# A change to a kernel

A Trainium2 kernel in Tile. Each change is traced through the code before it is run; then its result is given, and at the end why.

## The inputs

From the reference program:

~~~python
D_MODEL = 1024
BATCH = 1
SEQ = 1024
DEPTH = 2
ATTN_HEADS = 8
ATTN_KV_HEADS = 2
ATTN_HEAD_DIM = D_MODEL // ATTN_HEADS
ATTN_WIDTH = ATTN_HEADS * ATTN_HEAD_DIM
ATTN_KV_WIDTH = ATTN_KV_HEADS * ATTN_HEAD_DIM
ATTN_ROT_DIM = ATTN_HEAD_DIM // 4
IDX_HEADS = 8
IDX_DIM = 64
IDX_ROT_DIM = IDX_DIM // 4
INDEX_TOPK = 256
Q_BLOCK = 128
ROPE_THETA = 500000.0
GDN_HEADS = 8
GDN_DK = 128
GDN_DV = 128
GDN_QK_WIDTH = GDN_HEADS * GDN_DK
GDN_WIDTH = GDN_HEADS * GDN_DV
GDN_QKV_WIDTH = 2 * GDN_QK_WIDTH + GDN_WIDTH
CONV_K = 4
CHUNK = 64
N_BRANCH = 2
NORM_EPS = 1e-6
IN_SPLITS = [
    ATTN_WIDTH,
    ATTN_KV_WIDTH,
    ATTN_KV_WIDTH,
    ATTN_WIDTH,
    IDX_HEADS * IDX_DIM,
    IDX_DIM,
    IDX_HEADS,
    GDN_QKV_WIDTH,
    GDN_WIDTH,
    GDN_HEADS,
    GDN_HEADS,
    N_BRANCH * D_MODEL,
]
IN_COLS = sum(IN_SPLITS)
IN_SPLIT_IDX = [sum(IN_SPLITS[:i + 1]) for i in range(len(IN_SPLITS) - 1)]
kernel_name = "hybrid_dsa_gated_deltanet_parallel"
def setup_inputs(seed: int = 0) -> dict:
    key = jax.random.key(seed)
    ks = jax.random.split(key, 12)
    x = jax.random.normal(ks[0], (BATCH, SEQ, D_MODEL), jnp.float32)
    positions = jnp.broadcast_to(jnp.arange(SEQ, dtype=jnp.int32), (BATCH, SEQ))
    norm_gain = 1.0 + 0.02 * jax.random.normal(ks[1], (DEPTH, D_MODEL), jnp.float32)
    w_in = jax.random.normal(ks[2], (DEPTH, D_MODEL, IN_COLS), jnp.float32) * D_MODEL ** -0.5
    conv_w = jax.random.normal(ks[3], (DEPTH, CONV_K, GDN_QKV_WIDTH), jnp.float32) * CONV_K ** -0.5
    a_log = jnp.log(jax.random.uniform(ks[4], (DEPTH, GDN_HEADS), jnp.float32, 1.0, 16.0))
    dt = jnp.exp(jax.random.uniform(ks[5], (DEPTH, GDN_HEADS), jnp.float32,
                                    math.log(1e-3), math.log(1e-1)))
    dt_bias = dt + jnp.log(-jnp.expm1(-dt))
    gdn_norm_gain = 1.0 + 0.02 * jax.random.normal(ks[6], (DEPTH, GDN_DV), jnp.float32)
    idx_k_gain = 1.0 + 0.02 * jax.random.normal(ks[7], (DEPTH, IDX_DIM), jnp.float32)
    w_out = jax.random.normal(ks[8], (DEPTH, D_MODEL, D_MODEL), jnp.float32) * D_MODEL ** -0.5
    final_gain = 1.0 + 0.02 * jax.random.normal(ks[9], (D_MODEL,), jnp.float32)
    return {"x": x, "positions": positions, "norm_gain": norm_gain, "w_in": w_in,
            "conv_w": conv_w, "a_log": a_log, "dt_bias": dt_bias,
            "gdn_norm_gain": gdn_norm_gain, "idx_k_gain": idx_k_gain,
            "w_out": w_out, "final_gain": final_gain}
def setup_inputs(seed=0):
    import zlib
    import numpy as np
    out = dict(_drawn_inputs(seed))
    spreads = {}
    factors = {'norm_gain': 3.334, 'gdn_norm_gain': 6.059, 'idx_k_gain': 8.0, 'final_gain': 2.848}
    for name, (base, spread) in spreads.items():
        noise = np.random.default_rng([zlib.crc32(name.encode()), seed]).standard_normal(out[name].shape)
        drawn = base * np.exp(spread * noise) if base else spread * noise
        out[name] = __import__('jax').numpy.asarray(drawn.astype(out[name].dtype))
    for name, factor in factors.items():
        out[name] = (out[name] * factor).astype(out[name].dtype)
    return out
~~~

## The kernel

This version passes the check below. Parts that the changes do not touch are left out, as marked.

~~~python
import itertools
import math
from contextlib import ExitStack, contextmanager
import numpy as np
import concourse.bass as bass
import concourse.tile as tile
from concourse import mybir
from concourse._compat import with_exitstack
import concourse._compat as _compat
def _warn_once_fixed(msg, *args, **kwargs):
    kwargs.pop("level", None)
_compat.warn_once_per_call_stack = _warn_once_fixed
_compat.log.warn_once_per_call_stack = _warn_once_fixed
try:
    bass.log.warn_once_per_call_stack = _warn_once_fixed
except Exception:
    pass
F32 = mybir.dt.float32
F32R = mybir.dt.float32r
F16 = mybir.dt.float16
BF16 = mybir.dt.bfloat16
I32 = mybir.dt.int32
AF = mybir.ActivationFunctionType
OP = mybir.AluOpType
AX = mybir.AxisListType
PSUM = bass.MemoryType.PSUM
DRAM = bass.MemoryType.DRAM
P = 128
S = 1024
D = 1024
T = S // P
KT = D // P
HEADS = 8
KVH = 2
GROUP = HEADS // KVH
IDXH = 8
IDXD = 64
TOPK = 256
EPS = 1e-6
THETA = 500000.0
C_Q, C_K, C_V, C_ZA, C_IDX, C_QKVB, C_ZB, C_BETA, C_GA, C_GB = (
    0, 1024, 1280, 1536, 2560, 3144, 6216, 7240, 7256, 8280)
IDXW = 600
BIG = 3.0e38
MASKED = -1.0e30
SEL = list(range(TOPK // P, T))
SEL_STAGES = [([5], [4, 3, 2]), ([7], [6])]
SHARE, SCORE_COST, SEL_COST = 2.0, 1.5, 1.4
GATES = (4, 1, 1, 1, 1)
GATED = (0, HEADS - 1, HEADS)
FIRST = 2
LATER = 1
BETWEEN = 4
WARM = 8
LAG = 2
AHEAD, PLANNED, BEHIND = 1000, 2000, -10
AT_DECAYS, AT_EXP, AT_KEYS, AT_QUERIES, AT_PRODUCTS, AT_ROW, AT_DECAYED, AT_VALUES = (
    76, (126, 130, 134, 138), (100, 106), (142, 147), (151, 155, 159, 163), 152, 184, (204, 210))
AT_SECOND, AT_PAIRS, AT_CHUNKS, AT_NORMS, AT_OUTPUTS = 38, 336, 374, 537, (546, 552)
AT_SQUARES, AT_SUMS, AT_ROOTS, AT_GAINS, AT_SCALED = 187, (458, 537), 550, (541, 545), (610, 616)
STEP_PAIRS, STEP_CHUNKS = 6, 7
def instead(stack, then):
    stack.close()
    then()
    yield 0.0
def ap(t, offset, dims):
    return bass.AP(tensor=t.tensor, offset=t.offset + offset, ap=dims)
def interleave(gens):
    gens = list(gens)
    while gens:
        for g in list(gens):
            try:
                yield next(g)
            except StopIteration:
                gens.remove(g)
class Trunk:
    def __init__(self, ctx, tc, args):
# ... lines 78 to 81 left out
        self.const = ctx.enter_context(tc.tile_pool(name="const", bufs=1))
        self.dram = ctx.enter_context(tc.tile_pool(name="scratch", bufs=1, space=DRAM))
        self.small = ctx.enter_context(tc.tile_pool(name="small", bufs=2))
        self.quads = ctx.enter_context(tc.tile_pool(name="edge", bufs=1)).tile([P, 32], F32, name="edge")
        self.act = ctx.enter_context(tc.tile_pool(name="act", bufs=1))
        self.wp = ctx.enter_context(tc.tile_pool(name="bulk", bufs=1))
        self.tags, self.turn = {}, 0
        self.beside, self.credit = None, 0.0
        self.ahead, self.scored = {}, False
        self.plan, self.count, self.act_last = [], 0, None
        ctx.enter_context(self.banks(acc=(1, 2), tr=(1, 2)))
    @contextmanager
    def banks(self, **tags):
        with self.tc.tile_pool(name="psum", bufs=1, space=PSUM) as pool:
            self.tags.update({k: (pool, *v) for k, v in tags.items()})
            yield
            for k in tags:
                del self.tags[k]
    def bank(self, tag):
        if tag == "acc" and "more" in self.tags:
            self.turn = (self.turn + 1) % 3
            tag = "more" if self.turn == 0 else tag
        pool, n, bufs = self.tags[tag]
        return pool.tile([P, 512 * n], F32, name=tag, bufs=bufs)
    def tr(self):
        return self.bank("tr")
    def rsqrt(self, v, n, y=None, rows=P):
        nc = self.nc
        if y is None:
            y = self.small.tile([P, n], F32, name="rs_y")[:rows]
        t = self.small.tile([P, n], F32, name="rs_t")[:rows]
# ... lines 113 to 120 left out
    def split(self, hi, lo, src):
        self.nc.scalar.copy(hi, src)
        self.nc.vector.tensor_sub(lo, src, hi.bitcast(F32))
    def identity(self):
        nc = self.nc
        self.ident = self.const.tile([P, P], F32, name="ident")
        nc.gpsimd.memset(self.ident, 0.0)
        nc.gpsimd.affine_select(self.ident, self.ident, pattern=[[-1, P]], compare_op=OP.not_equal, fill=1.0,
                                base=0, channel_multiplier=1)
    def warm_up(self):
        pt = self.tr()
        for _ in range(WARM):
            self.nc.tensor.matmul(pt, self.ident, self.ident[:, None, :].to_broadcast([P, 4, P]), start=True, stop=True)
    def constants(self, first):
        nc, c = self.nc, self.const
        self.ones = c.tile([P, P], F32, name="ones")
        nc.gpsimd.memset(self.ones, 1.0)
        def tri(name, fill_in, fill_out, cm, step, base, dtype=F32):
            m = c.tile([P, P], dtype, name=name)
            nc.gpsimd.memset(m, fill_in)
            nc.gpsimd.affine_select(m, m, pattern=[[step, P]], compare_op=OP.is_ge, fill=fill_out, base=base,
                                    channel_multiplier=cm)
            return m
        self.tri_in = tri("tri_in", 1.0, 0.0, -1, 1, 0)
        self.tri_out = tri("tri_out", 1.0, 0.0, 1, -1, -1)
        self.tri_mid = c.tile([P, P], F32, name="tri_mid")
# ... lines 147 to 149 left out
        self.causal01 = c.tile([P, 2 * P], BF16, name="causal01")
# ... lines 151 to 153 left out
        self.xinit = c.tile([P, 8, 32], F32, name="xinit")
# ... lines 155 to 165 left out
        for l in range(self.depth):
            rows = first.tile([P, P], F32, name="rows", bufs=2)
# ... lines 168 to 171 left out
            f = c.tile([P, 97], F32, name=f"feat{l}")
# ... lines 173 to 175 left out
            g = c.tile([P, IDXD], F32, name=f"ig{l}")
            nc.sync.dma_start(out=g, in_=ap(self.idx_gain[l], 0, [[0, P], [1, IDXD]]))
            self.ig.append(g)
            al = c.tile([P, 8], F32, name=f"al{l}")
# ... lines 180 to 183 left out
            db = c.tile([P, 8], F32, name=f"db{l}")
            nc.sync.dma_start(out=db, in_=ap(self.dt_bias[l], 0, [[0, P], [1, 8]]))
            self.dtb.append(db)
    def rope_tables(self):
# ... lines 188 to 193 left out
        self.cos = c.tile([P, T, n], F32, name="cos")
        self.sin = c.tile([P, T, n], F32, name="sin")
        with self.tc.tile_pool(name="rope", bufs=1) as w:
            pos_i = w.tile([P, T], I32, name="pos_i")
            nc.sync.dma_start(out=pos_i, in_=self.positions.rearrange("b (t p) -> p (b t)", p=P))
            pos = w.tile([P, T], F32, name="pos")
            nc.vector.tensor_copy(pos, pos_i)
            inv = w.tile([P, n], F32, name="inv")
            for i, f in enumerate(freqs):
                nc.gpsimd.memset(inv[:, i:i + 1], float(f))
            r = w.tile([P, T, n], F32, name="r")
            nc.vector.tensor_mul(r, pos[:, :, None].to_broadcast([P, T, n]), inv[:, None, :].to_broadcast([P, T, n]))
            k = w.tile([P, T, n], F32, name="k")
# ... lines 207 to 214 left out
            t = w.tile([P, T, n], F32, name="t")
# ... lines 216 to 223 left out
    def rope(self, pool, v, tok, which, heads, eng=None):
# ... lines 225 to 231 left out
        a = pool.tile(shape, F32, name="rope_a", bufs=2)
        b = pool.tile(shape, F32, name="rope_b", bufs=2)
# ... lines 234 to 239 left out
    def make_h(self, pool, xs, gain, ht, ts):
        nc = self.nc
        ssq = self.small.tile([P, len(ts)], F32, name="n_ssq", bufs=4)
        for i, t in enumerate(ts):
            junk = pool.tile([P, D], F32, name="sq_junk", bufs=2)
# ... lines 245 to 247 left out
        for i, t in enumerate(ts):
            hn = pool.tile([P, D], F32, name="hn", bufs=2)
# ... lines 250 to 258 left out
    def tick(self, mm):
        if self.beside is None:
            return
        self.credit += SHARE
        with self.tc.issue_after(mm.ins):
            while self.credit > 0 and self.beside is not None:
                cost = next(self.beside, None)
                if cost is None:
                    self.beside, self.credit = None, 0.0
                else:
                    self.credit -= cost
    def at(self, pos, step):
        self.plan.append((pos, len(self.plan), step))
# ... lines 272 to 284 left out
    def w_tiles(self, srcs, n):
        nc, pool = self.nc, self.wp
        raw = pool.tile([P, 512], F32, name="w_raw", bufs=3)
        for o, w, a in srcs:
            dst = raw[:, o:o + w]
            if len(a.shape) == 3:
                dst = dst.rearrange("p (k c) -> p k c", k=a.shape[1])
            nc.sync.dma_start(out=dst, in_=a)
        hi = pool.tile([P, 512], F32R, name="w_hi", bufs=KT)
        lo = pool.tile([P, 512], F32R, name="w_lo", bufs=KT)
        self.split(hi[:, :n], lo[:, :n], raw[:, :n])
        return hi, lo
    def token_weights(self, w, pieces, now=True):
        def tiles():
            for k in range(KT):
                srcs, o = [], 0
                for c0, width in pieces:
                    srcs.append((o, width, w[k * P:(k + 1) * P, c0:c0 + width]))
                    o += width
                yield self.w_tiles(srcs, o)
        ws, gen = [], tiles()
        if now:
            ws.extend(gen)
        return ws, sum(x[1] for x in pieces), gen
    def proj_tokens(self, weights, act, evac, t0=0, tag=lambda t: "acc", then=None, lead=False):
        nc = self.nc
        ws, n, _ = weights
        order = [(t, k) for t in range(t0, T) for k in range(KT)]
        if then:
            order.sort(key=lambda x: (x[0], x[1]) if x[0] < T - 2 else (T - 2, x[1] + LAG * (x[0] == T - 1)))
        if lead:
            order.sort(key=lambda x: (t0, x[1] + LAG * (x[0] > t0)) if x[0] < t0 + 2 else (t0 + 2, 0))
        acc = {}
        for t, k in order:
            if t not in acc:
                acc[t] = self.bank(tag(t))
            ts = slice(t * P, (t + 1) * P)
            for i, (a, b) in enumerate(((act[0], 0), (act[0], 1), (act[1], 0))):
                mm = nc.tensor.matmul(acc[t][:, :n], a[:, k, ts], ws[k][b][:, :n], start=k == 0 and i == 0,
                                      stop=k == KT - 1 and i == 2)
            if then and t == T - 1:
                then[0].append(next(then[2]))
            if k == KT - 1:
                evac(t, acc.pop(t)[:, :n])
            if k % 4 == 3:
                self.tick(mm)
    def feat_weights(self, w, c0):
        return list(self.feat_tiles(w, c0))
    def feat_tiles(self, w, c0):
        for g in range(2):
            src = w[4 * g * P:4 * (g + 1) * P, c0:c0 + P].rearrange("(k p) c -> p k c", p=P)
            yield self.w_tiles([(0, 512, src)], 512)
    def proj_feat(self, ws, half, act, evac, tag="acc"):
        hs = slice(half * 512, half * 512 + 512)
        acc = self.bank(tag if isinstance(tag, str) else next(tag))[:, :512]
        for k in range(KT):
            cs = slice((k % 4) * P, (k % 4 + 1) * P)
            for i, (a, b) in enumerate(((0, 0), (0, 1), (1, 0))):
                mm = self.nc.tensor.matmul(acc, ws[k // 4][a][:, cs], act[b][:, k, hs], start=k == 0 and i == 0,
                                           stop=k == KT - 1 and i == 2)
                self.count += 1
                if not (k == KT - 1 and i == 2):
                    self.planned(mm.ins)
# ... lines 348 to 352 left out
    def token_phase(self, l, ip, ht, first):
# ... lines 354 to 356 left out
        self.ya = dr.tile([HEADS, P, S], F32, name="ya_gate")
        self.qs = dr.tile([S, D], F32, name="qs")
        self.ks = dr.tile([S, 256], F32, name="ks")
        self.vs = dr.tile([S, 256], F32, name="vs")
        self.masks = {t: dr.tile([P, (t + 1) * P], BF16, name=f"mask{t}") for t in SEL}
        raw = ip.tile([P, T, IDXW], F32, name="idx_raw")
        copy = lambda t, a, o: nc.scalar.copy(raw[:, t, o:o + 300], a)
        def evac(t, a, chunk):
            st = ip.tile([P, 512], F32, name="stage", bufs=3)
            nc.scalar.copy(st, a)
            rows = slice(t * P, (t + 1) * P)
            heads = 4 if chunk < 2 else 2
            v = st[:, :heads * P].rearrange("p (o h d) -> p o h d", o=1, d=P)
            self.rope(ip, v, slice(t, t + 1), self.rope_a, heads, nc.gpsimd)
            if chunk < 2:
                nc.gpsimd.dma_start(out=self.qs[rows, chunk * 512:chunk * 512 + 512], in_=st)
            else:
                nc.gpsimd.dma_start(out=self.ks[rows], in_=st[:, :256])
                nc.gpsimd.dma_start(out=self.vs[rows], in_=st[:, 256:])
        qkv = [self.token_weights(w, [(512 * ch, 512)], False) for ch in range(3)]
        second = self.token_weights(w, [(C_IDX, 300)], False)
        self.proj_tokens(first, ht, lambda t, a: copy(t, a, 300), then=second)
        if l == 0:
            with tc.tile_pool(name="rows", bufs=1) as p:
                self.constants(p)
        self.proj_tokens(second, ht, lambda t, a: copy(t, a, 0), SEL[0], then=qkv[0], lead=True)
        with tc.tile_pool(name="decay", bufs=1) as p:
            self.decays(l, p, raw)
        with tc.tile_pool(name="sel", bufs=1) as p, self.banks(wide=(2, 2)), ExitStack() as scoring:
            ps = scoring.enter_context(tc.tile_pool(name="tok", bufs=1))
            scores = {t: p.tile([P, (t + 1) * P], F32, name=f"scores{t}") for t in SEL}
            select = interleave([self.select(p, i, scores, *st) for i, st in enumerate(SEL_STAGES)])
            def signs():
                self.scored = True
                self.sp = scoring.enter_context(tc.tile_pool(name="signs", bufs=1))
            self.beside = itertools.chain(self.index_scores(l, ps, raw, scores), instead(scoring, signs), select)
            turns = itertools.cycle(("acc", "wide"))
            gates = [itertools.chain(*(self.feat_tiles(w, c + f * P) for f in range(2) for c in (C_ZA, C_GA)))]
            gates = [[], None, gates[0]]
            for ch in range(3):
                self.proj_tokens(qkv[ch], ht, lambda t, a: evac(t, a, ch),
                                 tag=lambda t: next(turns) if self.scored else "acc",
                                 then=qkv[ch + 1] if ch < 2 else gates, lead=ch > 0)
            for f in range(2):
# ... lines 401 to 403 left out
            self.scored = False
            for _ in self.beside or ():
                pass
            self.beside = None
    def decays(self, l, p, raw):
        nc = self.nc
        sm = self.small
        shape = [P, T, 8]
        mk = lambda n: sm.tile(shape, F32, name=n, bufs=1)
        self.beta = mk("beta")
        nc.scalar.activation(self.beta, raw[:, :, 584:592], AF.Exp, scale=-1.0)
        nc.vector.tensor_scalar(self.beta, self.beta, 1.0, None, op0=OP.add)
        nc.vector.reciprocal(self.beta, self.beta)
        z, u, w1, d, q = (p.tile(shape, F32, name=f"sp_{i}") for i in range(5))
        nc.vector.tensor_add(z, raw[:, :, 592:600], self.dtb[l][:, None, :].to_broadcast(shape))
        nc.vector.tensor_scalar(u, z, -1.0, None, op0=OP.mult)
        nc.vector.tensor_tensor(u, u, z, op=OP.min)
# ... lines 421 to 423 left out
        nc.scalar.activation(w1, w1, AF.Ln)
        nc.vector.tensor_scalar(q, d, 2.0 ** -24, None, op0=OP.max)
        nc.vector.reciprocal(q, q)
        nc.vector.tensor_mul(q, q, u)
# ... lines 428 to 431 left out
        g = p.tile(shape, F32, name="g")
        nc.vector.scalar_tensor_tensor(g, z, 0.0, w1, op0=OP.max, op1=OP.add)
        nc.vector.tensor_mul(g, g, self.nexpa[l][:, None, :].to_broadcast(shape))
        g2 = g.rearrange("p t h -> p (t h)")
        pt = self.tr()
        for i, m in enumerate((self.tri_in, self.tri_out, self.tri_mid, self.ones)):
            nc.tensor.matmul(pt[:, 64 * i:64 * i + 64], m, g2, start=True, stop=True)
        self.egc, self.egs, self.ngm, self.egt = mk("egc"), mk("egs"), mk("ngm"), mk("egt")
# ... lines 440 to 447 left out
        row = p.tile([64, 2, P], F32, name="row")
        nc.vector.tensor_copy(row[:, 0], pr[:64, :P])
        nc.scalar.activation(row[:, 1], pr[:64, P:2 * P], AF.Exp)
        self.rows = self.dram.tile([2, T, 8, P], F32, name="rows")
        nc.sync.dma_start(out=self.rows.rearrange("a t h c -> (t h) a c"), in_=row)
    def index_scores(self, l, p, raw, scores):
        nc = self.nc
        shape = [P, T, 8]
        wi = self.small.tile(shape, F32, name="w_idx", bufs=1)
        nc.vector.tensor_scalar(wi, raw[:, :, 576:584], IDXH ** -0.5 * IDXD ** -0.5, None, op0=OP.mult)
        kn2 = p.tile([P, T, 2, IDXD], F32, name="relu", bufs=3)
        kn = kn2[:, :, 0]
        sq = p.tile([P, T, IDXD], F32, name="relu", bufs=3)
        kr = raw[:, :, 512:576]
        nc.vector.tensor_mul(sq, kr, kr)
        ssq = self.small.tile([P, T], F32, name="k_ssq")
# ... lines 464 to 471 left out
        kh = p.tile([P, S], F32R, name="k_hi")
        kl = p.tile([P, S], F32R, name="k_lo")
        for half in range(2):
# ... lines 475 to 479 left out
            self.split(kh[:, hs], kl[:, hs], pt)
        t0 = SEL[0]
        q4 = raw[:, t0:, 0:512].rearrange("p t (h d) -> p t h d", d=IDXD)
        self.rope(p, q4, slice(t0, T), self.rope_i, IDXH)
        def queries(t):
            qh, ql = (p.tile([P, IDXH // 2, P], F32R, name=nm, bufs=2) for nm in ("qi_hi", "qi_lo"))
            pt = self.tr()
            for i in range(IDXH // 2):
                nc.tensor.transpose(pt[:, i * P:(i + 1) * P], raw[:, t, i * P:(i + 1) * P], self.ident)
            self.split(*(a.rearrange("p h t -> p (h t)") for a in (qh, ql)), pt)
            return qh, ql
        later = queries(t0)
        yield SCORE_COST
        for t in SEL:
            qh, ql = later
            n = (t + 1) * P
            sc = scores[t]
            parts = [slice(o, min(o + 512, n)) for o in range(0, n, 512)]
            some = 2 if n <= 512 else 1
            for i in range(0, IDXH // 2, some):
                rel = [p.tile([P, some, n], F32, name="relu", bufs=3) for _ in range(2)]
                ps = [self.bank("wide") for _ in range(2)]
                for u in range(some):
                    for cols in parts:
                        o = slice(512 * u + cols.start, 512 * u + cols.stop)
                        for j, (a, b) in enumerate(((qh, kh), (qh, kl), (ql, kh))):
                            for half in range(2):
                                rows = slice(IDXD * half, IDXD * half + IDXD)
                                nc.tensor.matmul(ps[half][:, o], a[rows, i + u], b[rows, cols], start=j == 0,
                                                 stop=j == 2)
                for half in range(2):
                    if some == 2:
                        nc.scalar.activation(rel[half], ps[half].rearrange("p (u c) -> p u c", u=2)[:, :, :n], AF.Relu)
                    else:
                        nc.scalar.activation(rel[half][:, 0], ps[half][:, :n], AF.Relu)
                for u in range(some):
                    for half in range(2):
# ... lines 517 to 523 left out
                if i + some == 2 and t + 1 < T:
                    later = queries(t + 1)
                yield SCORE_COST * 2 * n * some / S
            nc.vector.tensor_tensor(sc[:, n - P:n], sc[:, n - P:n], self.causal_sel, op=OP.min)
    def select(self, p, which, scores, on_dve, on_act):
        nc = self.nc
        blocks, n_dve = on_dve + on_act, len(on_dve)
        nb = len(blocks)
        sc = [scores[t] for t in blocks]
        mk = lambda n, dt=F32: p.tile([P, 4], dt, name=f"{n}{which}")[:, :nb]
        cnt, tau, dec = mk("t_cnt"), mk("t_tau"), mk("t_dec", I32)
        bits, cand, neg, neg1 = mk("t_bits", I32), mk("t_cand", I32), mk("t_neg", I32), mk("t_neg1", I32)
        f = lambda a, i: a[:, i:i + 1].bitcast(F32)
        def count(i, thr, op):
            junk = p.tile([P, S + 32], F16, name="t_junk", bufs=1)
            nc.vector.tensor_scalar(junk[:, :sc[i].shape[1]], sc[i], thr, 0.0, op0=op, op1=OP.add,
                                    accum_out=cnt[:, i:i + 1])
        for i in range(nb):
            count(i, 0.0, OP.is_ge)
            n = sc[i].shape[1]
            nc.vector.memset(tau[:, i:i + 1], float(n - TOPK if i < n_dve else n - 2 * TOPK))
# ... lines 545 to 547 left out
        nc.vector.tensor_scalar(bits, bits, 1 << 30, None, op0=OP.bitwise_or)
        yield SEL_COST
        for b in range(30, -1, -1):
            for i in range(n_dve, nb):
                n = sc[i].shape[1]
                junk = self.sp.tile([P, S], F16, name="t_sign", bufs=6)
                nc.scalar.activation(junk[:, :n], sc[i], AF.Sign, bias=f(bits, i), scale=-1.0,
                                     accum_out=cnt[:, i:i + 1])
            for i in range(n_dve):
                count(i, f(bits, i), OP.is_lt)
            nc.vector.scalar_tensor_tensor(cand, neg1 if b else neg, max(b - 1, 0), bits, op0=OP.logical_shift_left,
                                           op1=OP.bitwise_xor)
            nc.vector.tensor_tensor(dec, cnt, tau, op=OP.is_gt)
            nc.vector.scalar_tensor_tensor(bits, dec, b, cand, op0=OP.logical_shift_left, op1=OP.bitwise_xor)
            yield SEL_COST
        lo, far = mk("t_lo", I32), mk("t_far", I32)
        nc.vector.tensor_scalar(lo, bits, 0xFFFF, None, op0=OP.bitwise_and)
# ... lines 565 to 577 left out
        nc.vector.tensor_tensor(up, bits, step, op=OP.bitwise_xor)
        yield SEL_COST
        nc.vector.memset(cnt[:, :n_dve], 0.0)
        for i in range(n_dve, nb):
            count(i, f(up, i), OP.is_ge)
        nc.vector.tensor_scalar(dec, cnt, float(TOPK), None, op0=OP.is_ge)
        nc.vector.tensor_scalar(dec, dec, -1.0, None, op0=OP.mult)
        nc.vector.tensor_tensor(dec, dec, step, op=OP.bitwise_and)
        nc.vector.tensor_tensor(bits, bits, dec, op=OP.bitwise_xor)
        yield SEL_COST
        eqs, less = mk("t_eqs"), mk("t_less")
        sg = [None] * nb
        def signs(i):
            sg[i] = self.sp.tile([P, S], F16, name="t_sign", bufs=6)[:, :sc[i].shape[1]]
            nc.scalar.activation(sg[i], sc[i], AF.Sign, bias=f(bits, i), scale=-1.0, accum_out=cnt[:, i:i + 1])
        signs(0)
        for i, t in enumerate(blocks):
            n = (t + 1) * P
            if i + 1 < nb:
                signs(i + 1)
            eq = p.tile([P, S], F16, name="t_eq", bufs=1)[:, :n]
            run = p.tile([P, S + 32], F16, name="t_junk", bufs=1)[:, :n]
# ... lines 600 to 604 left out
            nc.vector.tensor_mul(run, run, eq)
            nc.vector.tensor_tensor(run, run, sg[i], op=OP.max)
            msk = scores[t].bitcast(BF16)[:, :n]
            nc.vector.tensor_scalar(msk, run, 0.0, MASKED, op0=OP.is_gt, op1=OP.mult)
            nc.gpsimd.dma_start(out=self.masks[t], in_=msk)
            yield SEL_COST
    def gated(self, l, ht, cz, cg, tag="acc", dst=None):
        nc = self.nc
        w, p = self.w_in[l], self.wp
        ws = self.ahead.pop(cz, None) or [self.feat_weights(w, c) for c in (cz, cg)]
        for half in range(2):
            b = p.tile([P, 512], F32, name="gate", bufs=2) if dst is None else dst[:, 512 * half:512 * half + 512]
            for i in range(2):
                def evac(hs, acc):
                    th = p.tile([P, 512], F32, name="th", bufs=2)
                    self.act_last = nc.scalar.activation(th, acc, AF.Tanh, scale=0.5).ins
                    nc.vector.scalar_tensor_tensor(b, th, 1.0, b if i else acc, op0=OP.add, op1=OP.mult)
                self.proj_feat(ws[i], half, ht, evac, tag)
            yield b
    def gate_a(self, l, ht, f, tag="acc", then=None, dst=None):
        for _ in self.gate_steps(l, ht, f, tag, then, dst):
            pass
    def gate_steps(self, l, ht, f, tag, then=None, dst=None):
        for half, b in enumerate(self.gated(l, ht, C_ZA + f * P, C_GA + f * P, tag, dst)):
            self.stored = self.nc.sync.dma_start(out=self.ya[f, :, 512 * half:512 * half + 512], in_=b).ins
            if half == 0 and then is not None:
                self.ahead[C_ZA + then * P] = [self.feat_weights(self.w_in[l], c + then * P) for c in (C_ZA, C_GA)]
            yield
    def feature_phase(self, l, ht):
        nc, tc = self.nc, self.tc
        self.yb = self.dram.tile([HEADS, P, S], F32, name="yb")
        self.turn = 0
        with tc.tile_pool(name="early", bufs=1) as pe, tc.tile_pool(name="decays", bufs=1) as pd, \
                tc.tile_pool(name="late", bufs=1) as pl, tc.tile_pool(name="keys", bufs=1) as pk, \
                tc.tile_pool(name="feat", bufs=1) as p, self.banks(ch=(1, 2), oc=(1, 1), more=(1, 1)):
            self.pe, self.pd, self.pk = pe, pd, pk
            self.pl = pl
            XF = pl.tile([P, T, 64], F32, name="xf")
            self.xps = [pe.tile([P, S + 4], F32, name=f"xp{i}") for i in range(2)]
# ... lines 644 to 646 left out
            for h in range(HEADS + 1):
# ... lines 648 to 653 left out
                if h in GATED:
                    i = 1 + GATED.index(h)
                    for f in range(sum(GATES[:i]), sum(GATES[:i + 1])):
                        dst = None if h < HEADS else p.tile([P, S], F32, name="kf", bufs=3)
# ... lines 658 to 687 left out
    def zeros(self, a):
        with self.tc.issue_after(self.behind):
            self.nc.vector.memset(a, 0.0)
    def decays_load(self, p, hd):
        nc, h = self.nc, hd["h"]
        E = hd["H"] = self.pd.tile([P, T, P], F32, name="H", bufs=2)
        with self.tc.issue_after((self.stored, self.taken, self.back)[min(h, 2)]):
            nc.sync.dma_start(out=E, in_=ap(self.rows, h * P, [[0, P], [8 * P, T], [1, P]]))
        masked = nc.gpsimd.affine_select(E, E, pattern=[[0, T], [1, P]], compare_op=OP.is_ge, fill=MASKED, base=0,
                                         channel_multiplier=-1)
        qe = hd["qe"] = self.pe.tile([P, S], F32, name="qe", bufs=1)
        queue, prior = (nc.sync, self.back) if h == 1 else (nc.gpsimd, masked.ins)
        with self.tc.issue_after(prior):
            queue.dma_start(out=qe.rearrange("p (t c) -> p t c", c=P),
                            in_=ap(self.rows, (T * 8 + h) * P, [[0, P], [8 * P, T], [1, P]]))
    def decays_exp(self, hd, first):
        for c in (first, first + 1):
            self.nc.scalar.activation(hd["H"][:, c], hd["H"][:, c], AF.Exp, bias=self.ngm[:, c, hd["h"]:hd["h"] + 1])
    def conv(self, l, p, ht, hd, name, base, bufs):
        nc = self.nc
        feat = self.feat[l]
        dst = hd[name] = p.tile([P, S], F32, name=name, bufs=bufs)
# ... lines 710 to 713 left out
        def evac(hs, acc):
            o = hs.start
            nc.scalar.copy(xp[:, 4 + o:516 + o], acc)
            self.act_last = nc.scalar.activation(dst[:, hs], acc, AF.Copy, scale=cw(3)).ins
# ... lines 718 to 729 left out
    def turned(self, src, half):
        pt = self.tr()
        for i in range(4):
            c = 4 * half + i
            self.nc.tensor.transpose(pt[:, i * P:(i + 1) * P], src[:, c * P:(c + 1) * P], self.ident)
        return pt
    def squares(self, pt, ssq):
        junk = self.wp.tile([P, 512], F32, name="th", bufs=2)
        self.nc.scalar.activation(junk, pt, AF.Square)
        self.nc.vector.tensor_reduce(ssq, junk.rearrange("p (c d) -> p c d", c=4), axis=AX.X, op=OP.add)
    def gdn_keys(self, p, hd, half):
        nc, sm = self.nc, self.small
        h = hd["h"]
        if half == 0:
            hd["kdec"] = self.pk.tile([P, T, P], F32, name="kdec", bufs=2)
            hd["ssq"] = sm.tile([P, 16], F32, name="g_ssq")
# ... lines 746 to 750 left out
        if half == 1:
            mk = lambda n: sm.tile([P, T], F32, name=n)
# ... lines 753 to 760 left out
    def gdn_row(self, p, hd):
        nc, sm = self.nc, self.small
        ptc = self.tr()
        nc.tensor.transpose(ptc[:T, :P], hd["nc"], self.ident)
        crow = sm.tile([T, P], F32, name="g_crow")
        nc.scalar.copy(crow, ptc[:T, :P])
        cscr = self.dram.tile([T * 4, 32], F32, name="cscr", bufs=2)
        nc.sync.dma_start(out=cscr.rearrange("(t b) i -> t (b i)", b=4), in_=crow)
        ccomp = hd["ccomp"] = sm.tile([P, 32], F32, name="g_ccomp")
        for q in range(4):
            nc.sync.dma_start(out=ccomp[32 * q:32 * q + 32], in_=cscr)
    def gdn_queries(self, hd, half):
        if hd["flat"]:
            nc, xq = self.nc, hd["xq"][:, 4:]
            if half == 0:
                nc.vector.transpose(xq, hd["qf"])
                nc.scalar.activation(xq, xq, AF.Square)
            return
        self.squares(self.turned(hd["qf"], half), hd["ssq"][:, 8 + 4 * half:12 + 4 * half])
        if half == 1:
            zq = hd["zq"] = self.small.tile([P, T], F32, name="g_zq")
            self.nc.vector.tensor_scalar(zq, hd["ssq"][:, 8:16], 4 * EPS, P * EPS, op0=OP.add, op1=OP.mult)
    def gdn_sums(self, hd, half):
        nc = self.nc
        a, b = (hd[k].rearrange("p c i -> p (c i)")[:, 512 * half:512 * half + 512] for k in ("A", "kdec"))
        if half == 0:
            hd["ro"] = self.pl.tile([P, 32], F32, name="ro", bufs=2)
        ro = hd["ro"]
        nc.vector.transpose(b, a)
        nc.vector.tensor_reduce(ro[:, 16 * half:16 * half + 16], b.rearrange("p (b d) -> p b d", d=32), axis=AX.X,
                                op=OP.add)
        if half == 1:
            nc.vector.scalar_tensor_tensor(ro, hd["rq"], P * P * EPS, ro, op0=OP.mult, op1=OP.add)
    def gdn_roots(self, hd):
        nc = self.nc
        pt = self.tr()[:32, :32]
        nc.tensor.matmul(pt, hd["ro"], self.quads, start=True, stop=True)
        ms = self.pl.tile([P, 32], F32, name="ms", bufs=1)[:32]
        nc.vector.tensor_scalar(ms, pt, 4 * EPS * P * EPS, None, op0=OP.add)
        rs = self.rsqrt(ms, 32, rows=32)
        row = self.dram.tile([32, 32], F32, name="roots", bufs=2)
        nc.gpsimd.dma_start(out=row, in_=rs)
        nc.gpsimd.dma_start(out=hd["vb"].rearrange("p c i -> p (c i)"), in_=ap(row, 0, [[0, P], [1, S]]))
    def gdn_squares(self, hd):
        hd["rq"] = self.pl.tile([P, 32], F32, name="rq", bufs=2)
        self.nc.vector.tensor_reduce(hd["rq"], hd["xq"][:, 4:].rearrange("p (b d) -> p b d", d=32), axis=AX.X, op=OP.add)
    def gdn_products(self, p, hd, c):
        nc = self.nc
        kf, H = hd["kf"], hd["H"]
        if c == 0:
            hd["A"] = self.pl.tile([P, T, P], F32, name="A", bufs=2)
# ... lines 812 to 820 left out
    def gdn_inverse(self, p, hd):
        with self.tc.high_priority(offset=AHEAD - PLANNED):
            self.inverse_blocks(p, hd["H"], hd["ccomp"])
    def gdn_values(self, p, hd, half):
        nc = self.nc
        if half == 0:
            hd["vb"] = self.pl.tile([P, T, P], F32, name="vb", bufs=2)
        pt = self.turned(hd["vv"], half)
        for i in range(4):
            c = 4 * half + i
            nc.scalar.activation(hd["vb"][:, c], pt[:, i * P:(i + 1) * P], AF.Copy, scale=hd["br"][:, c:c + 1])
    def gdn_chunks(self, p, hd):
# ... lines 833 to 836 left out
        osq = None if flat else sm.tile([P, T], F32, name="g_osq")
        hd["osq"] = osq
        st = None
        for c in range(T):
# ... lines 841 to 843 left out
            else:
                pk = self.bank("ch")[:, :P]
                nc.tensor.matmul(pk, kf[:, cs], st, start=True, stop=True)
                r = self.pl.tile([P, P], F32, name="g_r", bufs=2)
# ... lines 848 to 851 left out
            u = self.pl.tile([P, P], F32, name="g_u", bufs=2)
            nc.scalar.copy(u, pu)
            yield
            if c < T - 1:
                pn = self.bank("ch")[:, :P]
                nc.tensor.matmul(pn, kdec[:, c], u, start=True, stop=True)
                new = self.pl.tile([P, P], F32, name="g_s", bufs=2)
# ... lines 859 to 870 left out
            else:
                junk = self.pl.tile([P, P], F32, name="o_junk", bufs=1)
# ... lines 873 to 875 left out
    def gdn_finish(self, l, p, ht, hd):
# ... lines 877 to 879 left out
        def norms():
            o = hd["vb"]
            ms = self.small.tile([P, T], F32, name="g_ms")
            nc.vector.scalar_tensor_tensor(ms, hd["osq"], 1.0 / P, hd["zq"], op0=OP.mult, op1=OP.add)
            rs = self.rsqrt(ms, T)
            nc.vector.tensor_mul(o, o, rs[:, :, None].to_broadcast([P, T, P]))
        def outputs(half):
            h, b = hd["h"], gates[half]
            pt = self.tr()
            for i in range(4):
                nc.tensor.transpose(pt[:, i * P:(i + 1) * P], hd["vb"][:, 4 * half + i], self.ident)
            self.behind = nc.vector.scalar_tensor_tensor(b, pt, feat[:, 96:97], b, op0=OP.mult, op1=OP.mult).ins
            nc.sync.dma_start(out=self.yb[h, :, 512 * half:512 * half + 512], in_=b)
        def flat(name, half):
            return hd[name].rearrange("p c i -> p (c i)")[:, 512 * half:512 * half + 512]
        def gains(half):
            b = gates[half]
            self.behind = nc.vector.scalar_tensor_tensor(b, flat("vb", half), feat[:, 96:97], b, op0=OP.mult,
                                                         op1=OP.mult).ins
        def scaled(half):
            y = flat("vb", half)
            nc.gpsimd.tensor_mul(y, y, gates[half])
            nc.gpsimd.dma_start(out=self.yb[hd["h"], :, 512 * half:512 * half + 512], in_=y)
# ... lines 903 to 911 left out
    def inverse_blocks(self, p, H, ccomp):
        nc = self.nc
        hs = self.dram.tile([T, 4, 32, 32], F32, name="hscr", bufs=2)
# ... lines 915 to 917 left out
        ln = self.pl.tile([P, 32, 32], F32, name="wide", bufs=1)
# ... lines 919 to 921 left out
        X = self.pl.tile([P, 8, 32], F32, name="xc", bufs=1)
        with self.tc.issue_after(scaled.ins):
            nc.vector.tensor_copy(X, self.xinit)
        for j in range(31):
            n = j // 4 + 1
            tmp = self.pl.tile([P, 8, 32], F32, name="xtmp", bufs=1)
# ... lines 928 to 931 left out
        xs = self.dram.tile([T, 4, 32, 32], F32, name="xscr", bufs=2)
# ... lines 933 to 937 left out
    def inverse_pairs(self, p, hd, XF):
        nc, nc_ = self.nc, hd["nc"]
        XT = H = hd["H"]
# ... lines 941 to 947 left out
        y2 = self.pl.tile([P, T, 32], F32, name="y2", bufs=1)
        pairs = [(slice(32 * b, 32 * b + 32), slice(32 * b + 32, 32 * b + 64)) for b in (0, 2)]
        py = self.bank("ch")
# ... lines 951 to 970 left out
        py = self.bank("ch")
# ... lines 972 to 980 left out
    def attention(self, l, ht, src, dst):
        with self.banks(wide=(1, 3), out=(1, 1)):
            with self.tc.tile_pool(name="rowp", bufs=1) as self.rp, self.tc.tile_pool(name="att", bufs=1) as p:
                mx = self.mixture(l, p, ht)
            return mx, self.out_half(l, mx, src, dst)
    def out_half(self, l, mx, src, dst):
        nc = self.nc
        def evac(t, a):
            rows = slice(t * P, (t + 1) * P)
            x = self.wp.tile([P, 512], F32, name="th", bufs=2)
            nc.gpsimd.dma_start(out=x, in_=src[rows, :512])
            self.halved = nc.vector.tensor_add(x, x, a).ins
            nc.gpsimd.dma_start(out=dst[rows, :512], in_=x)
        rest = self.token_weights(self.w_out[l], [(512, 512)], False)
        self.proj_tokens(self.token_weights(self.w_out[l], [(0, 512)]), mx, evac,
                         tag=lambda t: "out" if t < BETWEEN or t % 3 == 1 else "acc", then=rest)
        return rest
    def mixture(self, l, p, ht):
        nc = self.nc
        kt = [p.tile([P, KVH, S], F32R, name=n) for n in ("kt_hi", "kt_lo")]
        vt = [p.tile([P, T, 256], F32R, name=n) for n in ("vt_hi", "vt_lo")]
        def load(a, g):
            r = self.rp.tile([P, T, P], F32, name="pr", bufs=3)
            nc.sync.dma_start(out=r, in_=a[:, g * P:(g + 1) * P].rearrange("(t p) c -> p t c", p=P))
            return r
        def keys(g):
            raw = load(self.ks, g)
            for half in range(2):
                pt = self.tr()
                for i in range(4):
                    nc.tensor.transpose(pt[:, i * P:(i + 1) * P], raw[:, 4 * half + i], self.ident)
                hs = slice(512 * half, 512 * half + 512)
                self.split(kt[0][:, g, hs], kt[1][:, g, hs], pt)
        def vals(g):
            gs = slice(g * P, g * P + P)
            self.split(vt[0][:, :, gs], vt[1][:, :, gs], load(self.vs, g))
# ... lines 1017 to 1022 left out
        for k in range(-3, len(units)):
# ... lines 1024 to 1038 left out
            if k == LATER:
                for _ in gates:
                    pass
                mx = [self.act.tile([P, KT, S], F32R, name=n) for n in ("hi_t", "lo_t")]
# ... lines 1043 to 1046 left out
    def queries(self, p, t, g):
        nc = self.nc
        n = (t + 1) * P
        ts = slice(t * P, (t + 1) * P)
        heads = slice(GROUP * g, GROUP * g + GROUP)
        if g == 0 and t in SEL:
            self.mask[t] = p.tile([P, S], BF16, name="mask", bufs=2)
            nc.sync.dma_start(out=self.mask[t][:, :n], in_=self.masks[t])
        elif g == 0:
            self.mask[t] = self.causal01[:, (1 - t) * P:]
        raw = self.rp.tile([P, GROUP * P], F32, name="qraw", bufs=2)
        nc.sync.dma_start(out=raw, in_=self.qs[ts, 512 * g:512 * g + 512])
        ga, yb = (p.tile([P, GROUP, P], F32, name=nm, bufs=2) for nm in ("ga", "yb_t"))
        nc.sync.dma_start(out=ga, in_=self.ya[heads, :, ts].rearrange("h p t -> p h t"))
        nc.sync.dma_start(out=yb, in_=self.yb[heads, :, ts].rearrange("h p t -> p h t"))
        qt = [p.tile([P, GROUP, P], F32R, name=nm, bufs=2) for nm in ("qt_hi", "qt_lo")]
        pt = self.tr()
        for i in range(GROUP):
            nc.tensor.transpose(pt[:, i * P:(i + 1) * P], raw[:, i * P:(i + 1) * P], self.ident)
        self.split(*(a.rearrange("p h t -> p (h t)") for a in qt), pt)
        return dict(t=t, qt=qt, ga=ga, yb=yb, mask=self.mask[t])
    def probabilities(self, p, q, kt, g, pair):
# ... lines 1069 to 1072 left out
        for i in range(pair, pair + 2):
            nmax = BIG
            row = (p if i > pair else self.rp).tile([P, S], F32, name="ps" if i > pair else "pr", bufs=2 if i > pair else 3)[:, :n]
            e = n if n <= 512 else n // 2
            w = max(e, 256)
            for o in range(0, n, e):
# ... lines 1079 to 1081 left out
                least, nmax = nmax, self.small.tile([P, 1], F32, name="a_nmax", bufs=8)
                nc.vector.tensor_tensor_reduce(row[:, o:o + e], ps[:, :e], mask[:, o:o + e], -scale, least, OP.add,
                                               OP.min, nmax)
            den = self.small.tile([P, 1], F32, name="a_den", bufs=4)
# ... lines 1086 to 1090 left out
    def values(self, p, q, rows, vt, g, pair, mx):
# ... lines 1092 to 1094 left out
        for j0 in range(0, t + 1, 2):
# ... lines 1096 to 1102 left out
            pth = p.tile([P, 512], F32R, name="pt_hi", bufs=2)
            ptl = p.tile([P, 512], F32R, name="pt_lo", bufs=2)
# ... lines 1105 to 1111 left out
        ps = slice(pair, pair + 2)
# ... lines 1113 to 1118 left out
    def run(self):
# ... lines 1120 to 1122 left out
        for l in range(self.depth):
            new = self.dram.tile([S, D], F32, name=f"x{l}")
            with tc.tile_pool(name="idx", bufs=1) as ip:
                with tc.tile_pool(name="io", bufs=1) as p:
                    gain = p.tile([P, D], F32, name="gain")
# ... lines 1128 to 1132 left out
                        def each(t, xs):
                            nc.gpsimd.dma_start(out=src[t * P:(t + 1) * P, 512:], in_=xs[t][:, 512:])
                            self.make_h(p, xs, gain, ht, [t])
                        self.residual(l, p, src, rest, first, each)
                    else:
                        ht = [self.act.tile([P, KT, S], F32R, name=n) for n in ("hi_t", "lo_t")]
# ... lines 1139 to 1147 left out
        with tc.tile_pool(name="io", bufs=1) as p:
            gain = p.tile([P, D], F32, name="gain")
# ... lines 1150 to 1153 left out
    def row(self, a, v):
        self.nc.sync.dma_start(out=a, in_=ap(v, 0, [[0, P], [1, D]]))
    def residual(self, l, p, src, rest, then=None, each=None):
        nc = self.nc
        xs = []
        for t in range(T):
            a = p.tile([P, D], F32, name="x", bufs=T)
# ... lines 1161 to 1172 left out
            def evac(t, a):
                s = xs[t][:, 512:]
                nc.vector.tensor_add(s, s, a)
                if each:
                    each(t, xs)
            self.proj_tokens(rest[1], rest[0], evac, then=then, lead=True)
        return xs
    def finish(self, p, xs, gain):
# ... lines 1181 to 1183 left out
        ahead = p.tile([P, 512], F32, name="ahead")
        nc.vector.tensor_mul(ahead, xs[T - 1][:, halves[0]], gain[:, halves[0]])
        for t in range(T):
            ssq = [self.small.tile([P, 1], F32, name=f"f_ssq{i}", bufs=4) for i in range(2)]
            for a, hs in zip(ssq, halves):
                junk = p.tile([P, 512], F32, name="sq_junk", bufs=2)
# ... lines 1190 to 1193 left out
            y = p.tile([P, D], F32, name="hn", bufs=2)
# ... lines 1195 to 1203 left out
def kernel_body(ctx, tc, *args):
    Trunk(ctx, tc, args).run()
_INS = ["x", "positions", "norm_gain", "w_in", "conv_w", "a_log", "dt_bias", "gdn_norm_gain", "idx_k_gain",
        "w_out", "final_gain"]
_OUTS = [((1, S, D), "float32")]
def kernel(**inputs):
# ... lines 1210 to 1213 left out
    for name in _INS:
        a = np.ascontiguousarray(inputs[name])
        arrays[f"in_{name}_dram"] = a
        args.append(nc.dram_tensor(f"in_{name}_dram", a.shape, mybir.dt.from_np(a.dtype), kind="ExternalInput").ap())
    for i, (shape, dtype) in enumerate(_OUTS):
        args.append(nc.dram_tensor(f"out_{i}_dram", shape, mybir.dt.from_np(np.dtype(dtype)),
# ... lines 1220 to 1225 left out
~~~

## The check

Each version is built for the chip and then run in the instruction-level simulator with its race detector on. The run must end, and the outputs must be finite and agree with the reference within bounds. A version can fail by a data race, a semaphore race, a deadlock, NaN or inf, wrong values, a read of memory that it has not written, or a refusal by the build. The simulator fills memory that was never written with NaN and refuses most reads of bytes that still belong to an earlier tile. Tile gives a tile its slot at its first write; tiles of one tag take their slots in the order in which the code first writes them, while other ready work may be reordered; a deadlock over slots is found when the kernel is built. The race detector takes semaphore waits and drains, with what follows from them, as order. Queue order serves between TensorE's matmuls and transposes, except in the row-tile case below; on another engine it does not order a compute instruction's write after an earlier compute instruction's read, whatever the distance. It also counts as data races, when nothing orders them, two engines on one PSUM bank and 32-partition quadrant, reads included; two matmuls from different row tiles of one tiling mode into one bank and quadrant; and two Pool instructions in which different Q7 cores both read or both write the same 16 partitions, the cores being counted from each operand's start partition. A wait on an engine's compute instruction covers its earlier compute instructions. Most reads of SBUF or PSUM bytes last written under another tensor's name are refused, padding included.

## Change 1, to the kernel above

~~~diff
--- before.py
+++ after.py
@@ -88,7 +88,7 @@
         self.tags, self.turn = {}, 0
         self.beside, self.credit = None, 0.0
         self.ahead, self.scored = {}, False
-        self.plan, self.count, self.act_last = [], 0, None
+        self.plan, self.count, self.act_last, self.block = [], 0, None, 0
         ctx.enter_context(self.banks(acc=(1, 2), tr=(1, 2)))
     @contextmanager
     def banks(self, **tags):
@@ -385,11 +385,12 @@
         with tc.tile_pool(name="sel", bufs=1) as p, self.banks(wide=(2, 2)), ExitStack() as scoring:
             ps = scoring.enter_context(tc.tile_pool(name="tok", bufs=1))
             scores = {t: p.tile([P, (t + 1) * P], F32, name=f"scores{t}") for t in SEL}
-            select = interleave([self.select(p, i, scores, *st) for i, st in enumerate(SEL_STAGES)])
+            streams = [self.select(p, i, scores, *st) for i, st in enumerate(SEL_STAGES)]
             def signs():
                 self.scored = True
                 self.sp = scoring.enter_context(tc.tile_pool(name="signs", bufs=1))
-            self.beside = itertools.chain(self.index_scores(l, ps, raw, scores), instead(scoring, signs), select)
+            self.beside = itertools.chain(self.early(self.index_scores(l, ps, raw, scores), streams[0]),
+                                          instead(scoring, signs), interleave(streams))
             turns = itertools.cycle(("acc", "wide"))
             gates = [itertools.chain(*(self.feat_tiles(w, c + f * P) for f in range(2) for c in (C_ZA, C_GA)))]
             gates = [[], None, gates[0]]
@@ -489,9 +490,11 @@
             self.split(*(a.rearrange("p h t -> p (h t)") for a in (qh, ql)), pt)
             return qh, ql
         later = queries(t0)
+        self.block = t0
         yield SCORE_COST
         for t in SEL:
             qh, ql = later
+            self.block = t
             n = (t + 1) * P
             sc = scores[t]
             parts = [slice(o, min(o + 512, n)) for o in range(0, n, 512)]
@@ -525,6 +528,12 @@
                     later = queries(t + 1)
                 yield SCORE_COST * 2 * n * some / S
             nc.vector.tensor_tensor(sc[:, n - P:n], sc[:, n - P:n], self.causal_sel, op=OP.min)
+    def early(self, scoring, stream):
+        for cost in scoring:
+            yield cost
+            if self.block > max(sum(SEL_STAGES[0], [])):
+                next(stream)
+                yield 0.0
     def select(self, p, which, scores, on_dve, on_act):
         nc = self.nc
         blocks, n_dve = on_dve + on_act, len(on_dve)
@@ -550,7 +559,8 @@
         for b in range(30, -1, -1):
             for i in range(n_dve, nb):
                 n = sc[i].shape[1]
-                junk = self.sp.tile([P, S], F16, name="t_sign", bufs=6)
+                junk = self.sp.tile([P, S], F16, name="t_sign", bufs=6) if which else \
+                    p.tile([P, 5 * P], F16, name="t_first", bufs=1)
                 nc.scalar.activation(junk[:, :n], sc[i], AF.Sign, bias=f(bits, i), scale=-1.0,
                                      accum_out=cnt[:, i:i + 1])
             for i in range(n_dve):
~~~

### Trace

1. Hunks in order.
- `__init__` adds the Python integer `self.block`, initially 0.
- `token_phase` names the two select generators `streams`, wraps the scoring generator in `self.early(..., streams[0])`, and puts `interleave(streams)` after `instead(scoring, signs)`.
- `index_scores` sets `self.block = t0` before its first yield and `self.block = t` at each block's head.
- `early` is new: after each scoring yield it may advance stream 0 once and yield 0.0.
- `select`'s bit loop takes its ACT junk from tag `t_first`, `[P, 640]` F16, one slot in `p`, when `which` is 0. Stream 1 keeps `t_sign` in `self.sp`.
- No PSUM tag, DRAM tile or explicit semaphore changes.

2. When does stream 0 start? `max(sum(SEL_STAGES[0], []))` concatenates `[5]` and `[4, 3, 2]`, so the maximum is 5 and the test needs block 6 or 7. The first yield comes with `self.block = t0 = 2`, so no advance follows. Block 2 has n=384 and `some=2`: two yields with block 2. Block 5 has n=768, `some=1`, four yields, still no advance.

After block 5's fourth yield the generator resumes and runs `nc.vector.tensor_tensor(sc[:, n - P:n], ..., self.causal_sel, op=OP.min)` on `scores[5]`. It then sets `self.block = 6` and traces the first group of block 6 before yielding. The first `next(stream)` therefore follows the final write of `scores[5]` in trace order, and those of 4, 3 and 2 too. Tile draws the read-after-write edges from trace order. No stale score is read.

3. Could layer 1 start early because `self.block` is still 7 from layer 0? The scoring generator reaches its first yield only after `self.block = t0`, and `early` tests only after a yield. The assignment before `yield SCORE_COST` closes this.

4. How far does stream 0 go before `signs()`? Blocks 6 and 7 have n=896 and 1024, so `some=1` and `range(0, 4, 1)` gives four yields each: eight advances.
- Advance 1 runs the four `count(i, 0.0, OP.is_ge)`, the `tau` memsets, the bit setup, then yields.
- Advances 2 to 8 run b=30 down to b=24, one yield each.

The loop runs to b=0, so 24 more steps remain. The later `self.sp.tile(... "t_sign" ...)` inside the nested `signs(i)` is reached only after the loop, from the interleaved part. By then `instead` has closed `scoring` and `signs()` has set `self.sp`. Neither a missing attribute in layer 0 nor the closed layer-0 pool in layer 1 can be touched by stream 0. `StopIteration` cannot escape `next(stream)`, because eight advances do not exhaust it.

5. Does the last scoring step complete? After block 7's fourth yield, `early` advances the stream, yields 0.0, then resumes scoring, which writes the causal minimum into `scores[7]` and ends. Then `instead` runs, and only afterwards does stream 1, which reads 7 and 6, first execute. `interleave(streams)` copies the list and resumes stream 0 at b=23, stream 1 from its start. Each has its own names through `f"{n}{which}"`, so their bits and counts do not mix. Stream 0 ending first is handled by `gens.remove(g)`.

6. Does a 0.0 cost confuse `tick`? It tests `cost is None`; 0.0 leaves credit unchanged and the loop continues with another scoring step, which costs 2·SCORE_COST·n/S, positive. Exhaustion is still signalled only by None. `issue_after(mm.ins)` adds edges only on the matmul's engine, and `select`'s printed lines contain no TensorE instruction.

7. Is `t_first` large enough and legal? Stream 0 has `n_dve = 1`, so ACT handles blocks 4, 3, 2: n = 640, 512, 384. `junk[:, :n]` is at most 640 of 640 columns. It is an F16 write to SBUF, element-aligned, with the same Sign instruction, bias column and `accum_out` as before. Nothing reads the junk. Each of the three tiles per bit is written once in trace order, so a single slot rotates from one ACT write to the next with no outstanding reader. No cycle can form: each successor needs only the preceding ACT write to finish.

8. Is `cnt` defined when `dec` is formed? In each bit, ACT writes columns 1 to 3 and DVE writes column 0 through `count(0, ..., OP.is_lt)`. All four are fresh before `tensor_tensor(dec, cnt, tau, ...)`. The next ACT write into `cnt` is a tracked write after that read, and its bias `f(bits, i)` is the value DVE just wrote. Lines 545 to 547 are left out; their place in the sequence is unchanged.

9. Does stream 0 share a slot with scoring? `t_junk`, with bufs=1, is used only by select; scoring uses `relu`, `k_hi`, `k_lo`, `qi_hi`, `qi_lo` and, through `rope`, `rope_a` and `rope_b` in `ps`. Scoring's PSUM use is `wide` and `tr`, while select takes no PSUM bank. Closing `tok` does not free `t_first`, which lives in `p`. Mask stores occur only at the end of `select`, after `scores[t]` is no longer needed, so the bitcast overwrite does not meet scoring.

10. Space is the remaining question. Select's tiles in `p` now become live beside `tok`. Printed sizes per partition:
- `act` 65536; `bulk` 6144+16384+16384+4096+4096 = 47104.
- `idx` 19200+6144 plus small rope tiles.
- scores 33·512 = 16896, `t_junk` 2112, `t_eq` 2048, `t_first` 1280.
- `tok` 12288+8192+8192 = 28672 plus rope scratch, about 6144 if eight columns per head are taken.

That sums to 203424 bytes against roughly 212992 usable by the Trainium skill's SBUF page, leaving 9568 for constants, small tiles and remaining scratch. Printed constants come to about 7.5 KB, and `small` has a few KB. This is tight, but rope shapes and the left-out tiles prevent an exact total. Pool `p` was opened below `tok`, and how far pools reserve by total or by liveness is not printed, so no refusal follows.

11. Weighing. Order of scores, the stale block, `self.sp`, slot sizes and rotations all close. The riskiest new access is the early ACT read of `scores[4]` and DVE read of `scores[5]` during scoring; `self.block = t` set after the preceding block's causal minimum closes it. SBUF space is the only open risk. The forecast is a pass, with a build refusal for space as the likeliest alternative.

Verdict before the run: it passes the check (chance of passing: 75 in 100).

### Result

The version passed the check. It also gave the right result on a Trainium2 chip.

## Why change 1 passed

A near version read memory that it had not written, or went out of bounds:

~~~text
RuntimeError: Attempt to read data for sbuf tensor scores5_14893 (id: 2347) accessed memory that's potentially conflicting with
  - x_13798 (line 1169, id: 2211)
  - x_13819 (line 1169, id: 2218)
~~~

From that version to this one:

~~~diff
--- before.py
+++ after.py
@@ -491,4 +491,5 @@
             return qh, ql
         later = queries(t0)
+        self.block = t0
         yield SCORE_COST
         for t in SEL:
~~~

`index_scores` yields `SCORE_COST` before any block is scored, and `early` tests `self.block > max(sum(SEL_STAGES[0], []))`, that is above 5, after that yield too. `__init__` gives 0 only once. Layer 0's scoring leaves `self.block` at 7, so when layer 1 starts the counter is stale. `self.block = t0` sets it to 2 before the yield; nothing then advances stream 0 until block 6. By then `self.block = t` stands after block 5's final causal minimum, so `scores[5]` down to `scores[2]` are traced as written before `select` reads them.

The near version lacks only that line. In layer 1 its first yield would run `next(stream)`, whose `count(0, 0.0, OP.is_ge)` reads `scores[5]` before any write. The message fits: a read of `scores5_14893` conflicts with `x_13798` and `x_13819`, likely tiles of `residual`'s `name="x"`, whose bytes were not yet replaced. The layer is inferred from the code; the message does not print it.

The deciding rule is the checker's: for most reads of SBUF or PSUM, the bytes read must have been last written under the tile's own name. Tile orders accesses as traced and does not supply a missing earlier write. The chip run gave the right result; no chip run of the near version is shown.

The trace in hindsight. Step 3 decided it: the stale 7 and the assignment before `yield SCORE_COST` are the near version's difference. Step 10 is false: "That sums to 203424 bytes" should be 195136 for the listed items (65536+47104+25344+16896+5440+28672+6144), so "leaving 9568" should be 17856. Its 6144 of rope scratch and part of its constants rest on left-out lines or a guess. The successful build settles the space doubt. Step 11 calls the early reads of `scores[4]` and `scores[5]` riskiest and credits `self.block = t`, which closes them only together with the reset of step 3. Steps 2 and 4 also pass over left-out lines of `index_scores` and `select`; step 8 names its own.

To carry over. When a change lets a generator advance another by an object-level progress counter, check the counter's value at the first yield of every later layer, and that it is reset before that yield.
